# Rescheduling of the Strassen-style FFN input units: earlier raw-buffer release, moved weight sums and PSUM evacuations, earlier transposes

A Trainium2 kernel in raw Bass, reviewed for correctness before it was run.

## The reference

~~~python
import math
import jax, jax.numpy as jnp
from jax import lax
import numpy as np
D_MODEL = 2048
BATCH = 1
SEQ = 256
DEPTH = 1
HEAD_DIM = 128
N_HEADS = D_MODEL // HEAD_DIM
H_A = N_HEADS // 2
H_B = N_HEADS - H_A
D_A = H_A * HEAD_DIM
D_B = H_B * HEAD_DIM
D_PROJ = 3 * D_A + 3 * D_B + H_B
DILATED_PATTERNS = ((128, 1), (512, 4), (2048, 16))
NUM_BUCKETS = 32
MAX_DISTANCE = 2048
FOX_BLOCK = 128
D_FF = ((8 * D_MODEL // 3 + 127) // 128) * 128
RMS_EPS = 1e-6
NEG_INF = -1e30
ATTN_SCALE = HEAD_DIM ** -0.5
kernel_name = "hybrid_dilated_fox_macaron"
def rmsnorm(x, g):
    xf = x.astype(jnp.float32)
    y = xf * lax.rsqrt(jnp.mean(xf * xf, axis=-1, keepdims=True) + RMS_EPS)
    return (y * g.astype(jnp.float32)).astype(x.dtype)
def swiglu_ffn(x, w_in, w_out):
    gate, up = jnp.split(x @ w_in, 2, axis=-1)
    return (jax.nn.silu(gate) * up) @ w_out
def t5_causal_bucket(dist):
    max_exact = NUM_BUCKETS // 2
    d = dist.astype(jnp.float32)
    large = max_exact + (jnp.log(jnp.maximum(d, 1.0) / max_exact)
                         / math.log(MAX_DISTANCE / max_exact)
                         * (NUM_BUCKETS - max_exact)).astype(jnp.int32)
    large = jnp.minimum(large, NUM_BUCKETS - 1)
    return jnp.where(dist < max_exact, dist, large)
def dilated_window_partial(q, k, v, rel_table, window, dilation):
    B, S, H, D = q.shape
    m = window // dilation
    L = m
    span = dilation * L
    Sp = -(-S // span) * span
    n = Sp // dilation
    nb = n // L
    def to_sub(t):
        t = jnp.pad(t, ((0, 0), (0, Sp - S), (0, 0), (0, 0)))
        t = t.reshape(B, n, dilation, H, D).transpose(0, 2, 3, 1, 4)
        return t.reshape(B, dilation, H, nb, L, D)
    def with_prev(t):
        prev = jnp.pad(t, ((0, 0), (0, 0), (0, 0), (1, 0), (0, 0), (0, 0)))[:, :, :, :-1]
        return jnp.concatenate([prev, t], axis=4)
    qs = to_sub(q)
    kw = with_prev(to_sub(k))
    vw = with_prev(to_sub(v))
    iq = jnp.arange(L)[:, None] + L
    ik = jnp.arange(2 * L)[None, :]
    delta = iq - ik
    band = (delta >= 0) & (delta <= m)
    bucket = t5_causal_bucket(jnp.clip(delta, 0, None) * dilation)
    bias = rel_table[bucket].astype(jnp.float32).transpose(2, 0, 1)
    blk = jnp.arange(nb)
    key_ok = (blk[:, None] * L + ik - L) >= 0
    mask = band[None] & key_ok[:, None, :]
    logits = jnp.einsum('bzhnqd,bzhnkd->bzhnqk', qs, kw) * ATTN_SCALE + bias[:, None]
    logits = jnp.where(mask, logits, NEG_INF)
    mx = jnp.max(logits, axis=-1)
    p = jnp.exp(logits - mx[..., None])
    den = jnp.sum(p, axis=-1)
    num = jnp.einsum('bzhnqk,bzhnkd->bzhnqd', p, vw)
    def from_sub(t):
        rest = t.shape[5:]
        t = t.reshape((B, dilation, H, n) + rest)
        t = jnp.moveaxis(t, 3, 1)
        return t.reshape((B, Sp, H) + rest)[:, :S]
    return from_sub(num), from_sub(den), from_sub(mx)
def dilated_attention(q, k, v, rel_table):
    parts = [dilated_window_partial(q, k, v, rel_table, w, d) for (w, d) in DILATED_PATTERNS]
    mx = jnp.max(jnp.stack([pt[2] for pt in parts], axis=0), axis=0)
    num = None
    den = None
    for pnum, pden, pmx in parts:
        scale = jnp.exp(pmx - mx)
        num = pnum * scale[..., None] if num is None else num + pnum * scale[..., None]
        den = pden * scale if den is None else den + pden * scale
    return num / den[..., None]
def forgetting_attention(q, k, v, log_f):
    B, S, H, D = q.shape
    c = jnp.cumsum(log_f, axis=1)
    c_k = c.transpose(0, 2, 1)
    nblk = S // FOX_BLOCK
    q_blocks = q.reshape(B, nblk, FOX_BLOCK, H, D).transpose(1, 0, 3, 2, 4)
    c_blocks = c.reshape(B, nblk, FOX_BLOCK, H).transpose(1, 0, 3, 2)
    kpos = jnp.arange(S)
    def block(args):
        q_blk, c_blk, i = args
        qpos = i * FOX_BLOCK + jnp.arange(FOX_BLOCK)
        logits = (jnp.einsum('bhqd,bkhd->bhqk', q_blk, k) * ATTN_SCALE
                  + c_blk[..., None] - c_k[:, :, None, :])
        logits = jnp.where(kpos[None, :] <= qpos[:, None], logits, NEG_INF)
        p = jax.nn.softmax(logits, axis=-1)
        return jnp.einsum('bhqk,bkhd->bhqd', p, v)
    out = lax.map(block, (q_blocks, c_blocks, jnp.arange(nblk)))
    return out.transpose(1, 0, 3, 2, 4).reshape(B, S, H, D)
def setup_inputs(seed: int = 0) -> dict:
    key = jax.random.key(seed)
    ks = jax.random.split(key, 17)
    f32 = jnp.float32
    def gain(k, shape):
        return (1.0 + 0.02 * jax.random.normal(k, shape)).astype(f32)
    x = jax.random.normal(ks[0], (BATCH, SEQ, D_MODEL), f32)
    ffn1_norm = gain(ks[1], (DEPTH, D_MODEL))
    ffn1_w_in = jax.random.normal(ks[2], (DEPTH, D_MODEL, 2 * D_FF), f32) * D_MODEL ** -0.5
    ffn1_w_out = jax.random.normal(ks[3], (DEPTH, D_FF, D_MODEL), f32) * D_FF ** -0.5
    mix_norm = gain(ks[4], (DEPTH, D_MODEL))
    w_in = jax.random.normal(ks[5], (DEPTH, D_MODEL, D_PROJ), f32) * D_MODEL ** -0.5
    q_norm_a = gain(ks[6], (DEPTH, HEAD_DIM))
    k_norm_a = gain(ks[7], (DEPTH, HEAD_DIM))
    q_norm_b = gain(ks[8], (DEPTH, HEAD_DIM))
    k_norm_b = gain(ks[9], (DEPTH, HEAD_DIM))
    forget_bias = (jnp.linspace(1.0, 4.0, H_B, dtype=f32)[None, :]
                   + 0.1 * jax.random.normal(ks[10], (DEPTH, H_B), f32))
    rel_bias_table = 0.5 * jax.random.normal(ks[11], (NUM_BUCKETS, H_A), f32)
    w_out = jax.random.normal(ks[12], (DEPTH, D_A + D_B, D_MODEL), f32) * (D_A + D_B) ** -0.5
    ffn2_norm = gain(ks[13], (DEPTH, D_MODEL))
    ffn2_w_in = jax.random.normal(ks[14], (DEPTH, D_MODEL, 2 * D_FF), f32) * D_MODEL ** -0.5
    ffn2_w_out = jax.random.normal(ks[15], (DEPTH, D_FF, D_MODEL), f32) * D_FF ** -0.5
    return {"x": x, "ffn1_norm": ffn1_norm, "ffn1_w_in": ffn1_w_in, "ffn1_w_out": ffn1_w_out,
            "mix_norm": mix_norm, "w_in": w_in, "q_norm_a": q_norm_a, "k_norm_a": k_norm_a,
            "q_norm_b": q_norm_b, "k_norm_b": k_norm_b, "forget_bias": forget_bias,
            "rel_bias_table": rel_bias_table, "w_out": w_out, "ffn2_norm": ffn2_norm,
            "ffn2_w_in": ffn2_w_in, "ffn2_w_out": ffn2_w_out}
def reference(x, ffn1_norm, ffn1_w_in, ffn1_w_out, mix_norm, w_in, q_norm_a, k_norm_a,
              q_norm_b, k_norm_b, forget_bias, rel_bias_table, w_out, ffn2_norm,
              ffn2_w_in, ffn2_w_out):
    B, S, _ = x.shape
    splits = np.cumsum([D_A, D_A, D_A, D_B, D_B, D_B]).tolist()
    for l in range(DEPTH):
        x = x + 0.5 * swiglu_ffn(rmsnorm(x, ffn1_norm[l]), ffn1_w_in[l], ffn1_w_out[l])
        h = rmsnorm(x, mix_norm[l])
        proj = h @ w_in[l]
        qa, ka, va, qb, kb, vb, f_pre = jnp.split(proj, splits, axis=-1)
        def heads(t, n_h):
            return t.reshape(B, S, n_h, HEAD_DIM).astype(jnp.float32)
        qa = rmsnorm(heads(qa, H_A), q_norm_a[l])
        ka = rmsnorm(heads(ka, H_A), k_norm_a[l])
        va = heads(va, H_A)
        qb = rmsnorm(heads(qb, H_B), q_norm_b[l])
        kb = rmsnorm(heads(kb, H_B), k_norm_b[l])
        vb = heads(vb, H_B)
        log_f = jax.nn.log_sigmoid(f_pre.astype(jnp.float32) + forget_bias[l].astype(jnp.float32))
        out_a = dilated_attention(qa, ka, va, rel_bias_table)
        out_b = forgetting_attention(qb, kb, vb, log_f)
        mixed = jnp.concatenate([out_a.reshape(B, S, D_A), out_b.reshape(B, S, D_B)],
                                axis=-1).astype(x.dtype)
        x = x + mixed @ w_out[l]
        x = x + 0.5 * swiglu_ffn(rmsnorm(x, ffn2_norm[l]), ffn2_w_in[l], ffn2_w_out[l])
    return x
_drawn_inputs = setup_inputs
def setup_inputs(seed=0):
    import zlib
    import numpy as np
    out = dict(_drawn_inputs(seed))
    spreads = {}
    factors = {'ffn1_norm': 6.069,
     'mix_norm': 6.224,
     'q_norm_a': 8.0,
     'k_norm_a': 8.0,
     'q_norm_b': 8.0,
     'k_norm_b': 8.0,
     'ffn2_norm': 7.337}
    for name, (base, spread) in spreads.items():
        noise = np.random.default_rng([zlib.crc32(name.encode()), seed]).standard_normal(out[name].shape)
        drawn = base * np.exp(spread * noise) if base else spread * noise
        out[name] = __import__('jax').numpy.asarray(drawn.astype(out[name].dtype))
    for name, factor in factors.items():
        out[name] = (out[name] * factor).astype(out[name].dtype)
    return out
~~~

## The kernel before

This version passed the check below.

Parts that the change does not touch are left out, as marked.

~~~python
import math
from contextlib import ExitStack
import numpy as np
import concourse.bass as bass
from concourse import mybir
P = 128
D_MODEL, SEQ, HEAD_DIM = 2048, 256, 128
D_FF = ((8 * D_MODEL // 3 + 127) // 128) * 128
KT = D_MODEL // P
FT = D_FF // P
TB = SEQ // P
H_A = H_B = 8
N_HEADS = H_A + H_B
D_A = H_A * HEAD_DIM
EPS = 1e-6
SCALE = HEAD_DIM ** -0.5
MASKED = -1e30
NUM_BUCKETS, MAX_DISTANCE = 32, 2048
PATTERNS = ((128, 1), (512, 4), (2048, 16))
VEC = 384
W = 512
UNITS = -(-D_FF // W)
UNIT_W = [min(W, D_FF - W * j) for j in range(UNITS)]
IN_HALVES = KT // 2
N_OUT = D_MODEL // W
PASSES = 2
GROUPS = N_HEADS // 4
N_QKV = 3 * GROUPS
RAW_SLOTS, QKV_RAW_SLOTS, SLOTS, ACT_SLOTS = 6, 3, 4, 4
ACT_PAIRS = -(-FT // 2)
T1, B11, G0, T2, B21, T3, G1, B22, T4, U0 = 0, 2, 4, 6, 8, 10, 12, 14, 16, 18
UNIT_HALVES = 22
LOAD = {"B11": 0, "B12": 1, "B22": 2, "G0": 3, "B21": 4, "G1": 5, "U0": 6, "U1": 7}
IN, OUT = [0, 0], [0, 0]
IN_LEN = 2 * IN_HALVES + UNIT_HALVES * (UNITS - 1)
OUT[0] = IN[0] + IN_LEN
QKV = OUT[0] + PASSES * FT
WO = QKV + N_QKV * IN_HALVES
IN[1] = WO + N_OUT * IN_HALVES
OUT[1] = IN[1] + IN_LEN
END = OUT[1] + PASSES * FT
IN_P, OUT_P = [0, 0], [0, 0]
OUT_P[0] = 8 * UNITS
QKV_P = OUT_P[0] + PASSES * ACT_PAIRS
WO_P = QKV_P + N_QKV * 4
IN_P[1] = WO_P + N_OUT * 4
OUT_P[1] = IN_P[1] + 8 * UNITS
END_P = OUT_P[1] + PASSES * ACT_PAIRS
# ... lines 49 to 54 left out
RAW_FULL = {}
for _n in range(END_P):
    RAW_FULL[_n] = 16 * (1 + sum(1 for _m in range(_n) if raw_slot(_m) == raw_slot(_n)))
WO_ORDER = ([(0, i) for i in range(6)] + [(1, i) for i in range(6)] + [(0, 6), (0, 7), (1, 6), (1, 7)]
            + [(n, i) for n in (2, 3) for i in range(IN_HALVES)])
WO_DONE = [13, 15, 23, 31]
def logit_slot(head):
    return IN_HALVES * (3 * (head // 4) + 2) + 5 + 2 * (head % 4)
def layer(nc, io, out):
    f32, f32r = mybir.dt.float32, mybir.dt.float32r
    ALU, ACT, AX = mybir.AluOpType, mybir.ActivationFunctionType, mybir.AxisListType
    ctx = ExitStack()
    with ctx:
# ... lines 68 to 139 left out
        bank = [ctx.enter_context(nc.psum_tensor(f"bank{i}", [P, W], f32)) for i in range(8)]
# ... lines 141 to 143 left out
        vec_dram = nc.dram_tensor("bias_vector", (1, H_A * VEC), f32).ap()
        scratch = nc.dram_tensor("bias_vectors", (P, H_A * VEC), f32).ap()
# ... lines 146 to 155 left out
        def sem(name):
            return ctx.enter_context(nc.semaphore(name))
# ... lines 158 to 186 left out
        probT_psum, probT_ready, o_psum, mix_hi, mix_ready = (
            sem(n) for n in ("probT_psum", "probT_ready", "o_psum", "mix_hi", "mix_ready"))
        stored = sem("stored")
        block = ctx.enter_context(nc.Block())
        @block.sync
        def _(sp):
            def free(n):
                for u in range(2):
                    if IN_P[u] <= n < OUT_P[u]:
                        j, i = (n - IN_P[u]) // 8, (n - IN_P[u]) % 8
                        if j == 0:
                            return weights_lo, IN[u] + 2 * i + 2
                        if i in (LOAD["B11"], LOAD["B21"]):
                            return sums_done, 4 * ((UNITS - 1) * u + j)
                        last = {LOAD["B12"]: T3, LOAD["B22"]: B22, LOAD["G0"]: G0, LOAD["G1"]: G1, LOAD["U0"]: U0, LOAD["U1"]: U0 + 2}[i]
                        return weights_lo, unit_half(u, j) + last + 2
                    end = (QKV_P, END_P)[u]
                    if OUT_P[u] <= n < end:
                        c, q = (n - OUT_P[u]) // ACT_PAIRS, (n - OUT_P[u]) % ACT_PAIRS
                        return weights_lo, OUT[u] + FT * c + min(2 * q + 2, FT)
                return weights_lo, QKV + 2 * (n - QKV_P) + 2
            def piece(n, src, tiles, w):
                slot = raw_slot(n)
                before = [m for m in range(n) if raw_slot(m) == slot]
                if before:
                    sem_free, value = free(before[-1])
                    sp.wait_ge(sem_free, value)
# ... lines 214 to 263 left out
        def _(pool):
# ... lines 265 to 285 left out
            pool.dma_start(scratch, vec_dram.to_broadcast([P, H_A * VEC])).then_inc(vec_copied, 16)
            pool.wait_ge(weights_lo, OUT[0])
            pool.dma_start(wf[:], io["w_in"][0].rearrange("(k p) f -> p k f", p=P)[:, :, 6 * D_A:6 * D_A + H_B]).then_inc(f_loaded, 16)
            pool.dma_start(f_bias[:], io["forget_bias"].to_broadcast([P, H_B])).then_inc(f_loaded, 16)
# ... lines 290 to 304 left out
        def _(pe):
            mm = nc.tensor.matmul
            def half(h, banks, ks, w, stationary, k_total):
                pe.wait_ge(weights_lo, h + 1)
                slot = h % SLOTS
                for i, k in enumerate(ks):
                    hi, lo = whi[:, slot, i * w:(i + 1) * w], wlo[:, slot, i * w:(i + 1) * w]
                    for b in range(TB):
# ... lines 313 to 315 left out
                        last = mm(banks[b][:, 0:w], stationary[:, k, 1, tok], hi, start=False, stop=k == k_total - 1,
                                  skip_group_check=True)
                last.then_inc(weights_used, 1)
            def x_turn(s, n):
                if s:
                    pe.wait_ge(x_updated, 8 * (s - 1) + 2 * (n + 1))
# ... lines 322 to 327 left out
                for i in range(4):
                    for b in range(TB):
                        last = nc.tensor.transpose(banks[i // 2][:, (i % 2) * SEQ + b * P:(i % 2) * SEQ + (b + 1) * P],
                                                   x[:, b, (4 * n + i) * P:(4 * n + i + 1) * P], ident[:])
                last.then_inc(x_psum, 1)
            def act_turn(u, j):
                pe.wait_ge(act_f_done, 2 * (UNITS * u + j + 1))
                if UNITS * u + j:
                    pe.wait_ge(act_copied, ACT_PAIRS * u + 2 * j)
                banks = act_turn_banks(j)
                for i in range(UNIT_W[j] // P):
                    for b in range(TB):
                        last = nc.tensor.transpose(banks[i // 2][:, (i % 2) * SEQ + b * P:(i % 2) * SEQ + (b + 1) * P],
                                                   gset[:, j % 2, b, i * P:(i + 1) * P], ident[:])
                last.then_inc(act_psum, 1)
            def small_products():
                pe.wait_ge(gains2_loaded, 6 * 16)
# ... lines 345 to 348 left out
            def form(h, bank_out, stationary, w, start):
                for i in range(2):
                    pe.wait_ge(weights_lo, h + i + 1)
                    slot = (h + i) % SLOTS
                    for k in range(2):
# ... lines 354 to 357 left out
                        last = mm(bank_out[:, 0:w], st_lo, hi, start=False, stop=i == 1 and k == 1, skip_group_check=True)
                    last.then_inc(weights_used, 1)
            def plain(h, k, banks, starts, w, last_k):
                pe.wait_ge(weights_lo, h + 1)
                slot = h % SLOTS
                for i in range(2):
                    hi, lo = whi[:, slot, i * w:(i + 1) * w], wlo[:, slot, i * w:(i + 1) * w]
                    for b in range(TB):
                        tok = slice(b * P, (b + 1) * P)
                        mm(banks[b][:, 0:w], xs[:, k + i, 0, tok], hi, start=starts[b] and k + i == 0, stop=False, skip_group_check=True)
                        mm(banks[b][:, 0:w], xs[:, k + i, 0, tok], lo, start=False, stop=False, skip_group_check=True)
                        last = mm(banks[b][:, 0:w], xs[:, k + i, 1, tok], hi, start=False, stop=k + i == last_k, skip_group_check=True)
                last.then_inc(weights_used, 1)
            def plain_unit(u):
                Y, V, Z, X = unit_banks(0)
                base, w, s = IN[u], UNIT_W[0], 2 * u
                for hh in range(IN_HALVES):
                    if u == 0 and hh % 2 == 0:
                        x_turn(0, hh // 2)
                    pe.wait_ge(x_ready, 16 * s + 2 * hh + 2)
                    plain(base + hh, 2 * hh, (Z, X), (True, True), w, KT - 1)
                    if u == 0 and hh == 7:
                        small_products()
                    if u == 1 and hh == 2:
                        x_turn(2, 3)
                for hh in range(IN_HALVES):
                    plain(base + IN_HALVES + hh, 2 * hh, (V, Y), (True, True), w, KT - 1)
            def unit(u, j):
                Y, V, Z, X = unit_banks(j)
                base, w, first = unit_half(u, j), UNIT_W[j], (UNITS - 1) * u + j - 1
                blk0, blk1 = slice(0, P), slice(P, 2 * P)
                if j == 1:
                    pe.wait_ge(silu_done, 2 * (UNITS * u + 1))
                    pe.wait_ge(s_ready, 4 * (u + 1))
                    if u == 0:
                        pe.wait_ge(vec_ready, 1)
                else:
                    pe.wait_ge(gate_added, 2 * first)
                form(base + T1, Z, lambda k, t: sf[:, 0, k, t, :], w, True)
                form(base + B11, Y, lambda k, t: xs[:, 8 + k, t, blk0], w, True)
                pe.wait_ge(copied, 3 * first + 1)
                for i in range(2):
                    plain(base + G0 + i, 2 * i, (Z, X), (False, True), w, -1)
                pe.wait_ge(copied, 3 * first + 2)
                form(base + T2, Y, lambda k, t: sf[:, 1, k, t, :], w, False)
                act_turn(u, j - 1)
                form(base + B21, V, lambda k, t: xs[:, 12 + k, t, blk0], w, True)
                pe.wait_ge(copied, 3 * first + 3)
                form(base + T3, Y, lambda k, t: sf[:, 2, k, t, :], w, False)
                for i in range(2):
                    plain(base + G1 + i, 4 + 2 * i, (Z, X), (False, False), w, 7)
                form(base + B22, Z, lambda k, t: sf[:, 3, k, t, :], w, False)
                pe.wait_ge(w_done, first + 1)
                form(base + T4, Y, lambda k, t: xs[:, 12 + k, t, blk1], w, False)
                for i in range(4):
                    plain(base + U0 + i, 2 * i, (V, Y), (False, False), w, 7)
            def ffn_out(u):
                for c in range(PASSES):
                    banks = out_banks[2 * c:2 * c + 2]
                    pe.wait_ge(act_copied, ACT_PAIRS * u + (2 * UNITS if c else 2 * (UNITS - 1)))
                    for k in range(FT):
                        h = OUT[u] + FT * c + k
                        slot, a = h % SLOTS, act_slot(u, c, k // 2)
                        pe.wait_ge(aw_ready, ACT_PAIRS * (PASSES * u + c) + k // 2 + 1)
                        pe.wait_ge(weights_lo, h + 1)
                        for b in range(TB):
                            tok = slice(b * P, (b + 1) * P)
                            st_hi, st_lo = aw_hi[:, a, k % 2, tok], aw_lo[:, a, k % 2, tok]
                            for i in range(2):
# ... lines 427 to 429 left out
                                last = mm(banks[i][b][:], st_lo, hi, start=False, stop=k == FT - 1, skip_group_check=True)
                        last.then_inc(weights_used, 1)
                        if c == 0 and k == 3:
                            act_turn(u, UNITS - 1)
                        if c == 1 and u == 0 and k in (4, 8):
                            x_turn(1, k // 4 - 1)
            def qk_turn(m, r):
# ... lines 437 to 439 left out
                for i in range(2):
                    for b in range(TB):
                        last = nc.tensor.transpose(turn_bank[:, i * SEQ + b * P:i * SEQ + (b + 1) * P],
                                                   qn[:, b, (2 * r + i) * P:(2 * r + i + 1) * P], ident[:])
                last.then_inc(qk_psum, 1)
            def forget_product():
                pe.wait_ge(wf_ready, 1)
                for b in range(TB):
                    tok = slice(b * P, (b + 1) * P)
                    at = b * 2 * H_B
                    for k in range(KT):
# ... lines 451 to 453 left out
                        last = mm(o_bank[:, at + H_B:at + 2 * H_B], xs[:, k, 0, tok], wf_lo[:, k, :], start=False, stop=k == KT - 1,
                                  skip_group_check=True)
                last.then_inc(f_psum, 1)
            def forget_sums():
                pe.wait_ge(nlf_ready, 1)
# ... lines 459 to 482 left out
            def prob_turn(head):
# ... lines 484 to 486 left out
                for c in range(3):
                    last = nc.tensor.transpose(probT_bank[:, c * P:(c + 1) * P], pnorm[:, head % 2, c * P:(c + 1) * P], ident[:])
                last.then_inc(probT_psum, 1)
            def weighted(head):
                g, col = head // 4, (head % 4) * P
# ... lines 492 to 522 left out
            def qkv():
                for t in range(IN_HALVES * N_QKV):
                    c, hh = t // IN_HALVES, t % IN_HALVES
                    if c == 0:
                        pe.wait_ge(x_ready, 16 + max(8, 2 * hh + 2))
                    half(QKV + t, acc[c % 2], (2 * hh, 2 * hh + 1), W, xs, KT)
                    between(t)
            def out_projection():
                for p, (n, i) in enumerate(WO_ORDER):
                    if n > 1 and i == 0:
                        pe.wait_ge(x_updated, 8 + 2 * (n - 1))
                    pe.wait_ge(mix_ready, 2 * i + 2)
                    half(WO + p, acc[n % 2], (2 * i, 2 * i + 1), W, mix, N_HEADS)
                    between(QKV - QKV + IN_HALVES * N_QKV + p)
                    for c in range(3):
                        if p == WO_DONE[c] + 3:
                            x_turn(2, c)
            pe.wait_ge(gains_loaded, 16)
            pe.wait_ge(ident_ready, 1)
            nc.tensor.transpose(bank[0][:, 0:KT], gain_rows[:], ident[0:KT, 0:KT]).then_inc(gains_psum, 1)
            plain_unit(0)
            for j in range(1, UNITS):
                unit(0, j)
            ffn_out(0)
            qkv()
            out_projection()
            plain_unit(1)
            for j in range(1, UNITS):
                unit(1, j)
            ffn_out(1)
        @block.scalar
        def _(act_e):
            A = nc.scalar.activation
            def loaded(n):
                act_e.wait_ge(raw_full[raw_slot(n)], RAW_FULL[n])
            def split(h, src, n_el):
                if h >= SLOTS:
                    act_e.wait_ge(weights_used, h - SLOTS + 1)
                A(whi[:, h % SLOTS, 0:n_el], src, ACT.Copy).then_inc(weights_hi, 1)
            def mixer_split(t):
                n = QKV_P + t // 2
                loaded(n)
                split(QKV + t, piece_half(n, t % 2, 2 * W), 2 * W)
            def x_split_hi(s, n):
                act_e.wait_ge(x_psum, 4 * s + n + 1)
                banks = x_turn_banks(s, n)
# ... lines 569 to 581 left out
            def silu(u, j):
                Y, V, Z, X = unit_banks(j)
                w, s = UNIT_W[j], j % 2
                act_e.wait_ge(rstd_ready, 2 * u + 1)
                if j == 0:
                    act_e.wait_ge(weights_used, IN[u] + IN_HALVES)
                else:
                    act_e.wait_ge(gate_added, 2 * ((UNITS - 1) * u + j))
                for b in range(TB):
                    src = (Z, X)[b][:, 0:w] if j == 0 else gset[:, s, b, 0:w]
                    A(gset[:, s, b, 0:w], src, ACT.Silu, scale=rstd[:, 2 * u, b:b + 1]).then_inc(silu_done, 1)
            def act_copy(u, j):
                act_e.wait_ge(act_psum, UNITS * u + j + 1)
                if u == 0 and j == 5:
                    act_e.wait_ge(vec_stored, 16)
                tiles, banks = UNIT_W[j] // P, act_turn_banks(j)
                for i in range(0, tiles, 2):
                    n = min(2, tiles - i)
                    A(act[:, 4 * j + i:4 * j + i + n, :], banks[i // 2][:, 0:n * SEQ].rearrange("p (k s) -> p k s", k=n),
                      ACT.Copy).then_inc(act_copied, 1)
            def act_window_hi(u, c, p):
                tiles = min(2, FT - 2 * p)
                act_e.wait_ge(act_copied, ACT_PAIRS * u + p + 1)
                if p >= ACT_SLOTS:
                    act_e.wait_ge(weights_used, OUT[u] + FT * c + 2 * (p - ACT_SLOTS) + 2)
                elif c:
                    act_e.wait_ge(weights_used, OUT[u] + FT)
                else:
                    act_e.wait_ge(weights_used, unit_half(u, UNITS - 1) + B22 + 2)
                A(aw_hi[:, act_slot(u, c, p), 0:tiles, :], act[:, 2 * p:2 * p + tiles, :], ACT.Copy).then_inc(aw_hi_ready, 1)
            def store(n, b=None):
                act_e.wait_ge(x_updated, 8 * 2 + 2 * n + (2 if b is None else b + 1))
                if b is None:
                    act_e.dma_start(out[0].rearrange("(b p) d -> p b d", p=P)[:, :, n * W:(n + 1) * W],
                                    x[:, :, n * W:(n + 1) * W]).then_inc(stored, 16)
                else:
                    act_e.dma_start(out[0, b * P:(b + 1) * P, n * W:(n + 1) * W], x[:, b, n * W:(n + 1) * W]).then_inc(stored, 16)
            def plain_unit(u):
                w2 = 2 * UNIT_W[0]
                for i in range(2 * IN_HALVES):
                    n = IN_P[u] + i // 2
                    if u == 0 and i in (0, 2, 4, 6):
                        x_split_hi(0, i // 2)
                    loaded(n)
                    split(IN[u] + i, piece_half(n, i % 2, w2), w2)
                    if u == 0 and i >= 7 and i < 11:
                        x_squares(0, i - 7)
                    if u == 1 and i == 6:
                        x_squares(2, 3)
                    if u == 1 and i == 7:
                        x_split_hi(2, 3)
                    if i == 12:
                        silu(u, 0)
                    if i == 13:
                        for f in range(4):
                            act_e.wait_ge(s_summed, 4 * u + (1, 3, 3, 4)[f])
                            A(sf[:, f, :, 0, :], s_sum(f), ACT.Copy).then_inc(s_hi, 1)
            def unit(u, j):
                Y, V, Z, X = unit_banks(j)
                base, n, w, s = unit_half(u, j), IN_P[u] + 8 * j, UNIT_W[j], j % 2
                first, w2 = (UNITS - 1) * u + j - 1, 2 * w
                act_e.wait_ge(sums_done, 4 * first + 1)
                for i in range(2):
                    split(base + T1 + i, tsum[:, i * w2:(i + 1) * w2], w2)
                loaded(n + LOAD["B11"])
                for i in range(2):
                    split(base + B11 + i, piece_half(n + LOAD["B11"], i, w2), w2)
                loaded(n + LOAD["G0"])
                split(base + G0, piece_half(n + LOAD["G0"], 0, w2), w2)
                act_e.wait_ge(weights_used, base + T1 + 2)
                A(gset[:, s, 1, 0:w], Z[:, 0:w], ACT.Copy).then_inc(copied, 1)
                split(base + G0 + 1, piece_half(n + LOAD["G0"], 1, w2), w2)
                act_e.wait_ge(sums_done, 4 * first + 3)
                split(base + T2, piece_half(n + LOAD["B11"], 0, w2), w2)
                act_e.wait_ge(weights_used, base + B11 + 2)
                act_e.wait_ge(act_f_done, 2 * (UNITS * u + j))
                A(p1s[:, 0:w], Y[:, 0:w], ACT.Copy).then_inc(copied, 1)
                split(base + T2 + 1, piece_half(n + LOAD["B11"], 1, w2), w2)
                loaded(n + LOAD["B21"])
                for i in range(2):
                    split(base + B21 + i, piece_half(n + LOAD["B21"], i, w2), w2)
                split(base + T3, piece_half(n + LOAD["B12"], 0, w2), w2)
                act_e.wait_ge(weights_used, base + T2 + 2)
                A(gset[:, s, 0, 0:w], Y[:, 0:w], ACT.Copy).then_inc(copied, 1)
                split(base + T3 + 1, piece_half(n + LOAD["B12"], 1, w2), w2)
                act_copy(u, j - 1)
                loaded(n + LOAD["G1"])
                for i in range(2):
                    split(base + G1 + i, piece_half(n + LOAD["G1"], i, w2), w2)
                loaded(n + LOAD["B22"])
                for i in range(2):
                    split(base + B22 + i, piece_half(n + LOAD["B22"], i, w2), w2)
                act_e.wait_ge(sums_done, 4 * first + 4)
                for i in range(2):
                    split(base + T4 + i, tsum[:, i * w2:(i + 1) * w2], w2)
                loaded(n + LOAD["U0"])
                for i in range(2):
                    split(base + U0 + i, piece_half(n + LOAD["U0"], i, w2), w2)
                loaded(n + LOAD["U1"])
                split(base + U0 + 2, piece_half(n + LOAD["U1"], 0, w2), w2)
                silu(u, j)
                split(base + U0 + 3, piece_half(n + LOAD["U1"], 1, w2), w2)
            def ffn_out(u):
                for c in range(PASSES):
                    for k in range(FT):
# ... lines 687 to 702 left out
            def head_squares(m):
                c = 3 * (m // 2) + m % 2
                act_e.wait_ge(weights_used, QKV + IN_HALVES * (c + 1))
                if m:
                    act_e.wait_ge(hss_ready, m)
# ... lines 708 to 721 left out
            def copy_v(g):
                c = 3 * g + 2
                act_e.wait_ge(weights_used, QKV + IN_HALVES * (c + 1))
                if g:
                    act_e.wait_ge(o_psum, 4 * g)
                for b in range(TB):
                    A(vN[:, b, :], acc[c % 2][b][:], ACT.Copy, scale=rstd[:, 1, b:b + 1]).then_inc(v_ready, 1)
            def exps(head):
                act_e.wait_ge(nmax_ready, head + 1)
                q = head % 2
                for b in range(TB):
                    c = slice(b * P, b * P + (b + 1) * P)
                    last = A(prob[:, q, c], prob[:, q, c], ACT.Exp, bias=nmx[:, q, b:b + 1],
                             **({"accum_out": den[:, q, b:b + 1]} if head >= H_A else {}))
                last.then_inc(exp_ready, 1)
            def copy_probT(head):
                act_e.wait_ge(probT_psum, head + 1)
# ... lines 739 to 805 left out
        def _(dve):
            V = nc.vector
# ... lines 808 to 821 left out
            def form_inputs(u):
                dve.wait_ge(x_ready, 16 * (2 * u + 1))
                V.tensor_tensor(xg[:], xs[:, KT // 2:KT, 0, :].bitcast(f32), xs[:, KT // 2:KT, 1, :].bitcast(f32),
                                ALU.add).then_inc(xg_ready, 1)
            def form_sums(u):
                dve.wait_ge(xg_ready, u + 1)
                A11, A21, A12, A22 = xg[:, 0:4, 0:P], xg[:, 0:4, P:2 * P], xg[:, 4:8, 0:P], xg[:, 4:8, P:2 * P]
                V.tensor_tensor(A22, A21, A22, ALU.add).then_inc(s_summed, 1)
                dve.wait_ge(s_summed, 4 * u + 1)
                V.tensor_tensor(A21, A11, A21, ALU.subtract).then_inc(s_summed, 1)
# ... lines 832 to 838 left out
            def x_stats(s):
                dve.wait_ge(ss_done, 8 * (s + 1))
                V.reduce_sum(xss[:, s, :], ss4[:, s, :, :], AX.X).then_inc(xss_ready, 1)
                dve.wait_ge(xss_ready, s + 1)
                V.tensor_scalar(xms[:, s, :], xss[:, s, :], 1.0 / D_MODEL, EPS, ALU.mult, ALU.add).then_inc(xms_ready, 1)
            def x_update(done, banks, n, factor):
                dve.wait_ge(weights_used, done)
                for b in range(TB):
                    V.scalar_tensor_tensor(x[:, b, n * W:(n + 1) * W], banks[b][:], factor, x[:, b, n * W:(n + 1) * W],
                                           ALU.mult, ALU.add).then_inc(x_updated, 1)
            def swiglu(u, j):
                Y, V_, Z, X = unit_banks(j)
                U, w, s = UNITS * u + j, UNIT_W[j], j % 2
                dve.wait_ge(weights_used, unit_half(u, j + 1) if j + 1 < UNITS else OUT[u])
                dve.wait_ge(rstd_ready, 2 * u + 1)
                dve.wait_ge(silu_done, 2 * U + 2)
                V.scalar_tensor_tensor(gset[:, s, 1, 0:w], Y[:, 0:w], rstd[:, 2 * u, 1:2], gset[:, s, 1, 0:w],
                                       ALU.mult, ALU.mult).then_inc(act_f_done, 1)
                if j:
                    V.tensor_tensor(p1s[:, 0:w], V_[:, 0:w], p1s[:, 0:w], ALU.add).then_inc(c11_done, 1)
                    dve.wait_ge(c11_done, (UNITS - 1) * u + j)
                up0 = p1s if j else V_
                V.scalar_tensor_tensor(gset[:, s, 0, 0:w], up0[:, 0:w], rstd[:, 2 * u, 0:1], gset[:, s, 0, 0:w],
                                       ALU.mult, ALU.mult).then_inc(act_f_done, 1)
            def act_window_lo(u, c, p):
                tiles, a = min(2, FT - 2 * p), act_slot(u, c, p)
                dve.wait_ge(aw_hi_ready, ACT_PAIRS * (PASSES * u + c) + p + 1)
                V.tensor_tensor(aw_lo[:, a, 0:tiles, :], act[:, 2 * p:2 * p + tiles, :], aw_hi[:, a, 0:tiles, :].bitcast(f32),
                                ALU.subtract).then_inc(aw_ready, 1)
            def small_values():
# ... lines 869 to 875 left out
                dve.wait_ge(vec_psum, 1)
                V.tensor_tensor(vec[:], bank[7][0:H_A, 0:VEC], vec_mask[:], ALU.add).then_inc(vec_ready, 1)
            def full(n):
                dve.wait_ge(raw_full[raw_slot(n)], RAW_FULL[n])
            def whole(n, w):
                return raw[:, raw_slot(n), 0:4 * w]
            def sum_t1(u, j):
# ... lines 883 to 885 left out
                if j > 1:
                    dve.wait_ge(weights_lo, unit_half(u, j - 1) + T4 + 2)
                V.tensor_tensor(tsum[:, 0:4 * w], whole(n + LOAD["B12"], w), whole(n + LOAD["B11"], w),
                                ALU.subtract).then_inc(sums_done, 1)
            def sum_t3(u, j):
                n, w = IN_P[u] + 8 * j, UNIT_W[j]
                full(n + LOAD["B22"])
                dve.wait_ge(sums_done, 4 * ((UNITS - 1) * u + j - 1) + 1)
                V.tensor_tensor(whole(n + LOAD["B12"], w), whole(n + LOAD["B22"], w), whole(n + LOAD["B12"], w),
                                ALU.subtract).then_inc(sums_done, 1)
            def sum_t2(u, j):
                n, w = IN_P[u] + 8 * j, UNIT_W[j]
                dve.wait_ge(sums_done, 4 * ((UNITS - 1) * u + j - 1) + 2)
                dve.wait_ge(weights_lo, unit_half(u, j) + B11 + 2)
                V.tensor_tensor(whole(n + LOAD["B11"], w), whole(n + LOAD["B12"], w), whole(n + LOAD["B11"], w),
                                ALU.add).then_inc(sums_done, 1)
            def sum_t4(u, j):
                n, w = IN_P[u] + 8 * j, UNIT_W[j]
                dve.wait_ge(sums_done, 4 * ((UNITS - 1) * u + j - 1) + 3)
                V.tensor_tensor(tsum[:, 0:4 * w], whole(n + LOAD["B21"], w), whole(n + LOAD["B11"], w),
                                ALU.subtract).then_inc(sums_done, 1)
            def plain_unit(u):
                w2 = 2 * UNIT_W[0]
                for i in range(2 * IN_HALVES):
                    if u == 0 and i in (0, 2, 4, 6):
                        x_split_lo(0, i // 2)
                    split(IN[u] + i, piece_half(IN_P[u] + i // 2, i % 2, w2), w2)
                    if u == 1 and i == 3:
                        x_update(IN[1], acc[1], 3, 1.0)
                    if u == 1 and i == 7:
                        x_split_lo(2, 3)
                    if i == 11:
                        x_stats(2 * u)
                        form_inputs(u)
                        form_sums(u)
                    if i == 13:
                        form_splits(u)
                    if u == 0 and i == 14:
                        small_values()
                sum_t1(u, 1)
                sum_t3(u, 1)
            def unit(u, j):
                Y, V_, Z, X = unit_banks(j)
                base, n, w, s = unit_half(u, j), IN_P[u] + 8 * j, UNIT_W[j], j % 2
                first, w2 = (UNITS - 1) * u + j - 1, 2 * w
                for i in range(2):
                    split(base + T1 + i, tsum[:, i * w2:(i + 1) * w2], w2)
                split(base + B11, piece_half(n + LOAD["B11"], 0, w2), w2)
                swiglu(u, j - 1)
                split(base + B11 + 1, piece_half(n + LOAD["B11"], 1, w2), w2)
                sum_t2(u, j)
                for i in range(2):
                    split(base + G0 + i, piece_half(n + LOAD["G0"], i, w2), w2)
                for i in range(2):
                    split(base + T2 + i, piece_half(n + LOAD["B11"], i, w2), w2)
                for i in range(2):
                    split(base + B21 + i, piece_half(n + LOAD["B21"], i, w2), w2)
                for i in range(2):
                    split(base + T3 + i, piece_half(n + LOAD["B12"], i, w2), w2)
                sum_t4(u, j)
                for i in range(2):
                    split(base + G1 + i, piece_half(n + LOAD["G1"], i, w2), w2)
                split(base + B22, piece_half(n + LOAD["B22"], 0, w2), w2)
                dve.wait_ge(weights_used, base + T3 + 2)
                dve.wait_ge(copied, 3 * first + 1)
                V.tensor_tensor(gset[:, s, 1, 0:w], Y[:, 0:w], gset[:, s, 1, 0:w], ALU.add).then_inc(w_done, 1)
                split(base + B22 + 1, piece_half(n + LOAD["B22"], 1, w2), w2)
                for i in range(2):
                    split(base + T4 + i, tsum[:, i * w2:(i + 1) * w2], w2)
                split(base + U0, piece_half(n + LOAD["U0"], 0, w2), w2)
                dve.wait_ge(weights_used, base + B22 + 2)
                dve.wait_ge(copied, 3 * first + 3)
                V.tensor_tensor(gset[:, s, 0, 0:w], Z[:, 0:w], gset[:, s, 0, 0:w], ALU.add).then_inc(gate_added, 1)
                dve.wait_ge(w_done, first + 1)
                V.tensor_tensor(gset[:, s, 1, 0:w], X[:, 0:w], gset[:, s, 1, 0:w], ALU.add).then_inc(gate_added, 1)
                split(base + U0 + 1, piece_half(n + LOAD["U0"], 1, w2), w2)
                if j + 1 < UNITS:
                    sum_t1(u, j + 1)
                split(base + U0 + 2, piece_half(n + LOAD["U1"], 0, w2), w2)
                split(base + U0 + 3, piece_half(n + LOAD["U1"], 1, w2), w2)
                if j + 1 < UNITS:
                    sum_t3(u, j + 1)
            def ffn_out(u):
                for c in range(PASSES):
                    for k in range(FT):
                        if c == 0 and k == 3:
                            swiglu(u, UNITS - 1)
                        if c and k == 3:
                            x_update(OUT[u] + FT, out_banks[0], 0, 0.5)
                            x_update(OUT[u] + FT, out_banks[1], 1, 0.5)
                        if k == 0:
# ... lines 977 to 983 left out
            def head_sums(m):
                dve.wait_ge(sq_done, 2 * (m + 1))
                V.reduce_sum(hss[:], sq[:].rearrange("p b (i d) -> p b i d", i=4), AX.X).then_inc(hss_ready, 1)
                dve.wait_ge(hss_ready, m + 1)
                V.tensor_scalar(hms[:], hss[:], 1.0 / HEAD_DIM, EPS, ALU.mult, ALU.add).then_inc(hms_ready, 1)
            def head_norm(m):
                c = 3 * (m // 2) + m % 2
# ... lines 991 to 1000 left out
            def forget_gate():
                dve.wait_ge(f_copied, 1)
                V.tensor_tensor(f_r[:], o_bank[:, 0:2 * TB * H_B].rearrange("p (b a h) -> p b a h", b=TB, a=2)[:, :, 0, :],
                                f_low[:], ALU.add).then_inc(f_added, 1)
                dve.wait_ge(f_added, 1)
                for b in range(TB):
                    V.scalar_tensor_tensor(f_z[:, b, :], f_r[:, b, :], rstd[:, 1, b:b + 1], f_bias[:],
                                           ALU.mult, ALU.add).then_inc(f_z_ready, 1)
                dve.wait_ge(f_z_ready, 2)
                V.scalar_tensor_tensor(f_m[:], f_z[:], -1.0, f_z[:], ALU.mult, ALU.min).then_inc(f_m_ready, 1)
                V.tensor_scalar(f_r[:], f_z[:], -1.0, 0.0, ALU.mult, ALU.max).then_inc(f_m_ready, 1)
            def forget_tiles(pair):
                if pair == 0:
# ... lines 1014 to 1017 left out
                for h in (2 * pair, 2 * pair + 1):
                    dve.wait_ge(row_psum, h + 1)
                    for b in range(TB):
                        lo, hi = b * P, b * P + (b + 1) * P
                        last = V.scalar_tensor_tensor(dmat[:, H_A + h, lo:hi], (logit_bank, probT_bank)[h % 2][:, 0:(b + 1) * P],
                                                      ncum[:, b, h:h + 1], causal[:, lo:hi], ALU.subtract, ALU.add)
                    last.then_inc(d_built, 1)
            def softmax_max(head):
                q = head % 2
                dve.wait_ge(logit_psum, head + 1)
                if head > 1:
                    dve.wait_ge(prob_ready, head - 1)
                V.tensor_tensor(prob[:, q, :], logit_bank[:, 0:3 * P], dmat[:, head, :], ALU.add).then_inc(logit_ready, 1)
                dve.wait_ge(logit_ready, head + 1)
                for b in range(TB):
                    last = V.reduce_max(mx[:, q, b:b + 1], prob[:, q, b * P:b * P + (b + 1) * P], AX.X)
                last.then_inc(max_ready, 1)
                dve.wait_ge(max_ready, head + 1)
                V.tensor_scalar(nmx[:, q, :], mx[:, q, :], -1.0, None, ALU.mult).then_inc(nmax_ready, 1)
            def softmax_norm(head):
                q = head % 2
                dve.wait_ge(exp_ready, head + 1)
                if head < H_A:
                    for b in range(TB):
                        c = slice(b * P, b * P + (b + 1) * P)
                        last = V.scalar_tensor_tensor(prob[:, q, c], prob[:, q, c], 1.0, mult[:, c], ALU.mult, ALU.mult,
                                                      accum_out=den[:, q, b:b + 1])
                    last.then_inc(den_ready, 1)
                    dve.wait_ge(den_ready, head + 1)
                V.reciprocal(rden[:, q, :], den[:, q, :]).then_inc(rden_ready, 1)
# ... lines 1048 to 1050 left out
                for b in range(TB):
                    c = slice(b * P, b * P + (b + 1) * P)
                    last = V.tensor_scalar(pnorm[:, q, c], prob[:, q, c], rden[:, q, b:b + 1], None, ALU.mult)
                last.then_inc(prob_ready, 1)
            def mix_split_lo(head):
                dve.wait_ge(mix_hi, head + 1)
# ... lines 1057 to 1135 left out
def kernel(**inputs):
# ... lines 1137 to 1140 left out
    io = {name: nc.dram_tensor(name, a.shape, mybir.dt.from_np(a.dtype), kind="ExternalInput").ap() for name, a in arrays.items()}
    out = nc.dram_tensor("out", (1, SEQ, D_MODEL), mybir.dt.float32, kind="ExternalOutput").ap()
# ... lines 1143 to 1146 left out
~~~

## The change

The change tightens the pipeline of the two feed-forward layers. Raw weight slots are handed back to the DMA queue as soon as their splits are finished, so the next pieces load earlier, and `sum_t2`, `sum_t4` and the gate additions move to points where the Vector engine would otherwise wait. The transposes of x and of the activations are issued one step ahead on TensorE, and their evacuations are placed where the Scalar engine has slack. The second output pass starts refilling its activation window as each slot drains instead of after the whole first pass.

~~~diff
--- before.py
+++ after.py
@@ -195,11 +195,9 @@
                     if IN_P[u] <= n < OUT_P[u]:
                         j, i = (n - IN_P[u]) // 8, (n - IN_P[u]) % 8
                         if j == 0:
                             return weights_lo, IN[u] + 2 * i + 2
-                        if i in (LOAD["B11"], LOAD["B21"]):
-                            return sums_done, 4 * ((UNITS - 1) * u + j)
-                        last = {LOAD["B12"]: T3, LOAD["B22"]: B22, LOAD["G0"]: G0, LOAD["G1"]: G1, LOAD["U0"]: U0, LOAD["U1"]: U0 + 2}[i]
+                        last = {LOAD["B11"]: T2, LOAD["B21"]: B21, LOAD["B12"]: T3, LOAD["B22"]: B22, LOAD["G0"]: G0, LOAD["G1"]: G1, LOAD["U0"]: U0, LOAD["U1"]: U0 + 2}[i]
                         return weights_lo, unit_half(u, j) + last + 2
                     end = (QKV_P, END_P)[u]
                     if OUT_P[u] <= n < end:
                         c, q = (n - OUT_P[u]) // ACT_PAIRS, (n - OUT_P[u]) % ACT_PAIRS
@@ -371,12 +369,12 @@
             def plain_unit(u):
                 Y, V, Z, X = unit_banks(0)
                 base, w, s = IN[u], UNIT_W[0], 2 * u
                 for hh in range(IN_HALVES):
-                    if u == 0 and hh % 2 == 0:
-                        x_turn(0, hh // 2)
                     pe.wait_ge(x_ready, 16 * s + 2 * hh + 2)
                     plain(base + hh, 2 * hh, (Z, X), (True, True), w, KT - 1)
+                    if u == 0 and hh < 3:
+                        x_turn(0, hh + 1)
                     if u == 0 and hh == 7:
                         small_products()
                     if u == 1 and hh == 2:
                         x_turn(2, 3)
@@ -394,14 +392,14 @@
                 else:
                     pe.wait_ge(gate_added, 2 * first)
                 form(base + T1, Z, lambda k, t: sf[:, 0, k, t, :], w, True)
                 form(base + B11, Y, lambda k, t: xs[:, 8 + k, t, blk0], w, True)
+                act_turn(u, j - 1)
                 pe.wait_ge(copied, 3 * first + 1)
                 for i in range(2):
                     plain(base + G0 + i, 2 * i, (Z, X), (False, True), w, -1)
                 pe.wait_ge(copied, 3 * first + 2)
                 form(base + T2, Y, lambda k, t: sf[:, 1, k, t, :], w, False)
-                act_turn(u, j - 1)
                 form(base + B21, V, lambda k, t: xs[:, 12 + k, t, blk0], w, True)
                 pe.wait_ge(copied, 3 * first + 3)
                 form(base + T3, Y, lambda k, t: sf[:, 2, k, t, :], w, False)
                 for i in range(2):
@@ -539,8 +537,9 @@
                             x_turn(2, c)
             pe.wait_ge(gains_loaded, 16)
             pe.wait_ge(ident_ready, 1)
             nc.tensor.transpose(bank[0][:, 0:KT], gain_rows[:], ident[0:KT, 0:KT]).then_inc(gains_psum, 1)
+            x_turn(0, 0)
             plain_unit(0)
             for j in range(1, UNITS):
                 unit(0, j)
             ffn_out(0)
@@ -604,9 +603,9 @@
                 act_e.wait_ge(act_copied, ACT_PAIRS * u + p + 1)
                 if p >= ACT_SLOTS:
                     act_e.wait_ge(weights_used, OUT[u] + FT * c + 2 * (p - ACT_SLOTS) + 2)
                 elif c:
-                    act_e.wait_ge(weights_used, OUT[u] + FT)
+                    act_e.wait_ge(weights_used, OUT[u] + min(2 * (ACT_PAIRS - ACT_SLOTS + p) + 2, FT))
                 else:
                     act_e.wait_ge(weights_used, unit_half(u, UNITS - 1) + B22 + 2)
                 A(aw_hi[:, act_slot(u, c, p), 0:tiles, :], act[:, 2 * p:2 * p + tiles, :], ACT.Copy).then_inc(aw_hi_ready, 1)
             def store(n, b=None):
@@ -619,10 +618,10 @@
             def plain_unit(u):
                 w2 = 2 * UNIT_W[0]
                 for i in range(2 * IN_HALVES):
                     n = IN_P[u] + i // 2
-                    if u == 0 and i in (0, 2, 4, 6):
-                        x_split_hi(0, i // 2)
+                    if u == 0 and i in (0, 2, 3, 4):
+                        x_split_hi(0, max(0, i - 1))
                     loaded(n)
                     split(IN[u] + i, piece_half(n, i % 2, w2), w2)
                     if u == 0 and i >= 7 and i < 11:
                         x_squares(0, i - 7)
@@ -650,28 +649,28 @@
                 split(base + G0, piece_half(n + LOAD["G0"], 0, w2), w2)
                 act_e.wait_ge(weights_used, base + T1 + 2)
                 A(gset[:, s, 1, 0:w], Z[:, 0:w], ACT.Copy).then_inc(copied, 1)
                 split(base + G0 + 1, piece_half(n + LOAD["G0"], 1, w2), w2)
-                act_e.wait_ge(sums_done, 4 * first + 3)
-                split(base + T2, piece_half(n + LOAD["B11"], 0, w2), w2)
                 act_e.wait_ge(weights_used, base + B11 + 2)
                 act_e.wait_ge(act_f_done, 2 * (UNITS * u + j))
                 A(p1s[:, 0:w], Y[:, 0:w], ACT.Copy).then_inc(copied, 1)
-                split(base + T2 + 1, piece_half(n + LOAD["B11"], 1, w2), w2)
+                act_e.wait_ge(sums_done, 4 * first + 3)
+                for i in range(2):
+                    split(base + T2 + i, piece_half(n + LOAD["B11"], i, w2), w2)
                 loaded(n + LOAD["B21"])
                 for i in range(2):
                     split(base + B21 + i, piece_half(n + LOAD["B21"], i, w2), w2)
                 split(base + T3, piece_half(n + LOAD["B12"], 0, w2), w2)
                 act_e.wait_ge(weights_used, base + T2 + 2)
                 A(gset[:, s, 0, 0:w], Y[:, 0:w], ACT.Copy).then_inc(copied, 1)
                 split(base + T3 + 1, piece_half(n + LOAD["B12"], 1, w2), w2)
-                act_copy(u, j - 1)
                 loaded(n + LOAD["G1"])
                 for i in range(2):
                     split(base + G1 + i, piece_half(n + LOAD["G1"], i, w2), w2)
                 loaded(n + LOAD["B22"])
                 for i in range(2):
                     split(base + B22 + i, piece_half(n + LOAD["B22"], i, w2), w2)
+                act_copy(u, j - 1)
                 act_e.wait_ge(sums_done, 4 * first + 4)
                 for i in range(2):
                     split(base + T4 + i, tsum[:, i * w2:(i + 1) * w2], w2)
                 loaded(n + LOAD["U0"])
@@ -906,10 +905,10 @@
                                 ALU.subtract).then_inc(sums_done, 1)
             def plain_unit(u):
                 w2 = 2 * UNIT_W[0]
                 for i in range(2 * IN_HALVES):
-                    if u == 0 and i in (0, 2, 4, 6):
-                        x_split_lo(0, i // 2)
+                    if u == 0 and i in (0, 2, 3, 4):
+                        x_split_lo(0, max(0, i - 1))
                     split(IN[u] + i, piece_half(IN_P[u] + i // 2, i % 2, w2), w2)
                     if u == 1 and i == 3:
                         x_update(IN[1], acc[1], 3, 1.0)
                     if u == 1 and i == 7:
@@ -932,37 +931,38 @@
                     split(base + T1 + i, tsum[:, i * w2:(i + 1) * w2], w2)
                 split(base + B11, piece_half(n + LOAD["B11"], 0, w2), w2)
                 swiglu(u, j - 1)
                 split(base + B11 + 1, piece_half(n + LOAD["B11"], 1, w2), w2)
+                split(base + G0, piece_half(n + LOAD["G0"], 0, w2), w2)
                 sum_t2(u, j)
-                for i in range(2):
-                    split(base + G0 + i, piece_half(n + LOAD["G0"], i, w2), w2)
+                split(base + G0 + 1, piece_half(n + LOAD["G0"], 1, w2), w2)
                 for i in range(2):
                     split(base + T2 + i, piece_half(n + LOAD["B11"], i, w2), w2)
-                for i in range(2):
-                    split(base + B21 + i, piece_half(n + LOAD["B21"], i, w2), w2)
+                split(base + B21, piece_half(n + LOAD["B21"], 0, w2), w2)
+                sum_t4(u, j)
+                split(base + B21 + 1, piece_half(n + LOAD["B21"], 1, w2), w2)
                 for i in range(2):
                     split(base + T3 + i, piece_half(n + LOAD["B12"], i, w2), w2)
-                sum_t4(u, j)
                 for i in range(2):
                     split(base + G1 + i, piece_half(n + LOAD["G1"], i, w2), w2)
-                split(base + B22, piece_half(n + LOAD["B22"], 0, w2), w2)
                 dve.wait_ge(weights_used, base + T3 + 2)
                 dve.wait_ge(copied, 3 * first + 1)
                 V.tensor_tensor(gset[:, s, 1, 0:w], Y[:, 0:w], gset[:, s, 1, 0:w], ALU.add).then_inc(w_done, 1)
-                split(base + B22 + 1, piece_half(n + LOAD["B22"], 1, w2), w2)
-                for i in range(2):
-                    split(base + T4 + i, tsum[:, i * w2:(i + 1) * w2], w2)
+                for i in range(2):
+                    split(base + B22 + i, piece_half(n + LOAD["B22"], i, w2), w2)
+                split(base + T4, tsum[:, 0:w2], w2)
+                dve.wait_ge(weights_used, base + G1 + 2)
+                dve.wait_ge(w_done, first + 1)
+                V.tensor_tensor(gset[:, s, 1, 0:w], X[:, 0:w], gset[:, s, 1, 0:w], ALU.add).then_inc(gate_added, 1)
+                split(base + T4 + 1, tsum[:, w2:2 * w2], w2)
                 split(base + U0, piece_half(n + LOAD["U0"], 0, w2), w2)
                 dve.wait_ge(weights_used, base + B22 + 2)
                 dve.wait_ge(copied, 3 * first + 3)
                 V.tensor_tensor(gset[:, s, 0, 0:w], Z[:, 0:w], gset[:, s, 0, 0:w], ALU.add).then_inc(gate_added, 1)
-                dve.wait_ge(w_done, first + 1)
-                V.tensor_tensor(gset[:, s, 1, 0:w], X[:, 0:w], gset[:, s, 1, 0:w], ALU.add).then_inc(gate_added, 1)
                 split(base + U0 + 1, piece_half(n + LOAD["U0"], 1, w2), w2)
+                split(base + U0 + 2, piece_half(n + LOAD["U1"], 0, w2), w2)
                 if j + 1 < UNITS:
                     sum_t1(u, j + 1)
-                split(base + U0 + 2, piece_half(n + LOAD["U1"], 0, w2), w2)
                 split(base + U0 + 3, piece_half(n + LOAD["U1"], 1, w2), w2)
                 if j + 1 < UNITS:
                     sum_t3(u, j + 1)
             def ffn_out(u):
~~~

## The check

The check is the build for the chip, then a run in the instruction-level simulator with its race detector on. The run must end, and the outputs must be finite and agree with the reference within bounds. The ways it can end:

A. it passes
B. a data race: two accesses to the same memory (SBUF, PSUM or DRAM) that nothing orders, a PSUM bank conflict among them
C. a semaphore race: a wait that different increments can meet, or an increment or clear that is not ordered with a wait and can change what the wait sees
D. deadlock or hang: instructions wait on each other for ever, whether the build finds the cycle, the simulator stops, or the run times out
E. NaN or inf turns up in an output or on the way
F. wrong values: finite, but they differ from the reference by more than the check allows
G. a read of memory that was never written or still holds another tile's data, or an access out of bounds
H. the build refuses the kernel: no space, an operand or instruction that the hardware rules do not allow, or a check of the builder such as low-precision accumulation
I. the chip stops the program with an error

## The review, before the run

**Raw slots (least trusted).** Each unit loads eight pieces into six slots, and SP refills a slot after the wait returned by `free`. The readers of the B11 piece, in DVE order, are:
- `sum_t1`
- the B11 splits
- `sum_t2`, which overwrites it in place with T2
- the T2 splits
- `sum_t4`, whose second operand is `whole(n + LOAD["B11"], w)`

The old release was `sums_done, 4 * ((UNITS - 1) * u + j)`, which is reached only when `sum_t4` completes. The new table has `LOAD["B11"]: T2`, so the release is `weights_lo >= unit_half(u, j) + 8`.

The new DVE order is both T2 splits (count +8), `split(base + B21, ...)` (count +9), then `sum_t4(u, j)`. The release therefore fires one split before the last reader starts.

The definition of `raw_slot` is not shown. With the six-slot rotation that `RAW_SLOTS` suggests, unit (0, 1) has B11 as piece 8 in slot 2. The next piece in slot 2 is 14, the U0 of the same unit. SP's waits for pieces 9 to 13 concern pieces 3 to 7 of unit 0, all older, so none holds it back.

The DMA of U0 may thus write slot 2 while `sum_t4` has yet to read it. `sum_t4` waits only for `sums_done` (4·first + 3), which says nothing about that DMA. Neither side orders the other, and this recurs in every unit with j ≥ 1. If the DMA won, T4 would be built from U0 data.

B21 with `LOAD["B21"]: B21` is safe. It needs +10, and the split that gives +10 follows `sum_t4` on DVE.

**tsum.** `sum_t4` now runs earlier. The T1 reads are finished by then: ACT's G0 splits waited for `weights_used` to cover both T1 halves, and DVE has followed those splits. ACT still waits for 4·first + 4 before the T4 splits.

**sum_t2.** It runs after `weights_lo` +4, so both engines have finished with the original B11. ACT waits for 4·first + 3 before T2.

**Activation transpose.** `act_turn(u, j - 1)` before G0 waits for `act_f_done`, which `swiglu` provides before the B11[1] split that PE already needs. Its banks cannot be among the current unit's four, since the old position already fell between writes to them. `act_copy` after B22 still precedes the next unit's splits.

**Gate additions.** X takes only G0 and G1, so `weights_used >= base + G1 + 2` suffices, and `w_done` orders the gset update. T4 still waits for `w_done` before it touches Y. `gate_added` still totals two per unit, and every waiter needs both.

**Progress.** ACT's split +16 needs 13 halves used and +17 needs 14. PE reaches these without T4. DVE's wait for +14 precedes only T4[1]. No cycle was found.

**x turns.** The sequence 0, 2, 3, 4 maps to turns 0 to 3 on both ACT and DVE, and PE supplies turn n+1 after `plain` hh = n. One doubt remains: turn 3 follows hh = 2, whose own `x_ready` wait asks only for 6, not 8. If turns 1 and 3 share banks and the omitted lines hold no wait, that is a second unordered reuse unless another of PE's waits covers it.

**Second-pass window.** Pair p waits for pair 18 + p of pass 0. With 22 pairs, four slots and a running slot count, (22 + p) % 4 equals (18 + p) % 4. That matches, assuming `act_slot` counts across passes as its arguments suggest.

**Build and numerics.** There are no new shapes, dtypes or allocations, and the arithmetic is unchanged apart from the order of two independent additions.

Chances: A 4%, B 89%, C 1%, D 2%, E 0.5%, F 2%, G 1%, H 0.3%, I 0.2%.

Forecast: B

## The result

The version failed with a data race.

~~~text
RaceCondition: Single-core race (core 0)
WRITE(raw_54) without proper synchronization with prior op READ(raw_54) which is DVE instruction #63, but this WRITE is only synchronized with DVE instructions through #61. The current op is SDMA packets on HWDGE queue of SP (qSPDynamicHW) engines 0,1,2,3,4,5,6,7,8,9,10,11,12,13,14,15 (#18 on engine 0).
Prior Instruction I-13422 : DVE TensorTensor wait:S[sums_done]>=3 out=[dt.float32@tsum_55_set:[[2048, 128], [1, 2048]]] in=[dt.float32@raw_54_set:[[12288, 128], [1, 2048]], dt.float32@raw_54_set+4096:[[12288, 128], [1, 2048]]] op=AluOpType.subtract  update:S[sums_done]++1
Current Instruction I-137 :  SP DMACopy wait:S[weights_lo]>=24 out=[dt.float32@raw_54_set+4096:[[12288, 128], [512, 4], [1, 512]]] in=[dt.float32@ffn1_w_in_set+6016:[[11008, 128], [1409024, 4], [1, 512]]] queue=qSPDynamicHW mode=Copy oob_is_err=True cce_op=AluOpType.bypass single_packet=False ant_dge_precooked=True  update:S[raw_full2]+=16
~~~

## The repair

A later version passed the same check. Against the failing version:

~~~diff
--- before.py
+++ after.py
@@ -190,19 +190,21 @@
         block = ctx.enter_context(nc.Block())
         @block.sync
         def _(sp):
             def free(n):
                 for u in range(2):
                     if IN_P[u] <= n < OUT_P[u]:
                         j, i = (n - IN_P[u]) // 8, (n - IN_P[u]) % 8
                         if j == 0:
                             return weights_lo, IN[u] + 2 * i + 2
-                        last = {LOAD["B11"]: T2, LOAD["B21"]: B21, LOAD["B12"]: T3, LOAD["B22"]: B22, LOAD["G0"]: G0, LOAD["G1"]: G1, LOAD["U0"]: U0, LOAD["U1"]: U0 + 2}[i]
+                        if i == LOAD["B11"]:
+                            return sums_done, 4 * ((UNITS - 1) * u + j)
+                        last = {LOAD["B21"]: B21, LOAD["B12"]: T3, LOAD["B22"]: B22, LOAD["G0"]: G0, LOAD["G1"]: G1, LOAD["U0"]: U0, LOAD["U1"]: U0 + 2}[i]
                         return weights_lo, unit_half(u, j) + last + 2
                     end = (QKV_P, END_P)[u]
                     if OUT_P[u] <= n < end:
                         c, q = (n - OUT_P[u]) // ACT_PAIRS, (n - OUT_P[u]) % ACT_PAIRS
                         return weights_lo, OUT[u] + FT * c + min(2 * q + 2, FT)
                 return weights_lo, QKV + 2 * (n - QKV_P) + 2
             def piece(n, src, tiles, w):
                 slot = raw_slot(n)
                 before = [m for m in range(n) if raw_slot(m) == slot]
~~~

## Why

**The fault.** The changed table in `free` gives `LOAD["B11"]: T2`, so the slot of the B11 piece is released at `weights_lo >= unit_half(u, j) + T2 + 2`. That point marks the end of the T2 splits. It is not the last read of the slot. `sum_t2` has rewritten the slot in place with T2, and `sum_t4` reads it as `whole(n + LOAD["B11"], w)`. The changed unit issues `split(base + B21, ...)` and then `sum_t4(u, j)` after both T2 splits.

**The tool's operands, decoded.**
- The prior read waits for `S[sums_done]>=3`, subtracts, and writes `tsum`. In `sum_t4` the wait is 4·first + 3 with first = (UNITS - 1)·u + j - 1, so first = 0 and the trip is u = 0, j = 1.
- A raw row is 12288 floats, which is six slots of 2048. The first input, at offset 0, is slot 0 and holds B21, piece 8 + 4 = 12. The second, at +4096, is slot 2 and holds B11, piece 8 + 0. Both fit a rotation modulo six.
- The DMA writes slot 2 and updates `raw_full2`. Its source offset 6016 is D_FF + 512 = 5504 + 512, the up half at the second 512 columns. That is the U0 piece of the same unit, piece 14, which also falls in slot 2.
- Its wait, `S[weights_lo]>=24`, is 16 + 6 + 2: 16 halves of the plain unit, plus T2, plus two.

The DVE numbers fit too. The second T2 split, the first B21 split and `sum_t4` are three consecutive DVE instructions, and the tool says the DMA is ordered through #61 while the reader is #63. `sum_t4` waits only on `sums_done`, which the DMA does not touch, so there is no order in the other direction either.

**The repair.** These two lines remove the race:

`if i == LOAD["B11"]:`
`return sums_done, 4 * ((UNITS - 1) * u + j)`

Each unit adds four to `sums_done`. The sums are chained by waits for 1, 2 and 3 above 4·first, so the fourth increment is `sum_t4` finishing. For this trip the wait becomes `sums_done` 4. This is a cure: the DMA now waits for its real last reader, as in the version before the change.

The repair keeps `LOAD["B21"]: B21`. That wait needs the second B21 split, which the new code issues on DVE after `sum_t4`, and the repaired version passed with it. Dropping B11 from the dictionary only follows from the two new lines.

Everything else in the change is untouched by the repair and passed with it: the x turns, `act_turn`, `act_copy`, the moved sums and gate additions, and the second-pass window. None of it needed repair. Moving `sum_t4` earlier did not create the fault. Under the new release its old, later place would also have been unprotected (not run).

**Not settled.** The run stopped at the first report. That later units race in the same way follows from the code if the six-slot rotation, whose definition is left out, holds there too; it is not shown.

## On a chip

It would probably do harm: the skill's page "VectorE: DVE Perf Modes" measures an fp32 `tensor_tensor` of 2048 elements at about 2.3 µs, and "DMA: Bandwidth & Descriptors" gives about 0.6 µs to first byte on the SP path. U0 data could therefore reach the slot while `sum_t4` is still to read it, giving a wrong T4 with no error raised. This rests on those pages and the code; no chip run is shown, and DMAs queued ahead or a stalled SP could hide it.

## The review in hindsight

The review forecast B and named the exact pair. The deciding step was to list every reader of the B11 slot in DVE order, including the in-place rewrite by `sum_t2` and the later operand of `sum_t4`. It then set that list against the new release count: "The release therefore fires one split before the last reader starts." The tool's #61 against #63 is that one split.

It also named the racing DMA from an assumed six-slot rotation ("The next piece in slot 2 is 14, the U0 of the same unit"), although `raw_slot` was left out. The offsets and `raw_full2` in the message confirm it. Its separate treatment of B21 was right: the repaired version keeps that early release and passes.

Its one open doubt, that x turn 3 might reuse banks without an order, pointed at lines left out above. The repaired version kept that sequence and passed, so the doubt did not turn into a fault.

## What to carry to other kernels

When a buffer's release moves to an earlier event, list all its readers in each engine's program order, including reads of a value written back into the same buffer. Check that the new event cannot fire before the last of them on each engine has finished. Two buffers that shared one release condition need separate checks: here B21 could use the count of its own second split, and B11 could not use the count of its T2 splits. A count that signals the end of one kind of consumer, such as the splits, says nothing about another consumer that the same engine issues later.
